# A change to a kernel

A Trainium2 kernel in Tile. Each change is traced through the code before it is run; then its result is given, and at the end why.

## The inputs

From the reference program:

~~~python
D_MODEL = 1024
BATCH = 1
SEQ = 2048
DEPTH = 1
CTX_LEN = 256
GRID_W = 64
EPS = 1e-6
NEG_INF = -1e30
GDN_HEADS = 4
GDN_DK = 128
GDN_DV = 128
GDN_QKV = GDN_HEADS * (2 * GDN_DK + GDN_DV)
GDN_WIDTH = GDN_HEADS * GDN_DV
SHORT_CONV = 5
CHUNK = 64
ATT_HEADS = 8
ATT_KV_HEADS = 2
ATT_GROUP = ATT_HEADS // ATT_KV_HEADS
ATT_HD = 64
ATT_WIDTH = ATT_HEADS * ATT_HD
ATT_KV_WIDTH = ATT_KV_HEADS * ATT_HD
WINDOW = 128
ATT_BLOCK = 128
ROPE_BASE = 10000.0
AXIS_DIM = ATT_HD // 2
STATE_SIZES = (GDN_QKV, 2 * GDN_HEADS, 2 * GDN_HEADS, ATT_KV_WIDTH, ATT_KV_WIDTH)
REST_SIZES = (GDN_WIDTH, ATT_WIDTH, ATT_WIDTH, D_MODEL, D_MODEL)
N_STATE = GDN_QKV + 4 * GDN_HEADS + 2 * ATT_KV_WIDTH
N_IN = N_STATE + GDN_WIDTH + 2 * ATT_WIDTH + 2 * D_MODEL
kernel_name = 'hybrid_gdn_swa_prefix_dit'
_drawn_inputs = setup_inputs
def setup_inputs(seed: int = 0) -> dict:
    key = jax.random.key(seed)
    ks = jax.random.split(key, 18)
    f32 = jnp.float32
    def nrm(k, shape, s):
        return jax.random.normal(k, shape, f32) * s
    x = nrm(ks[0], (BATCH, SEQ, D_MODEL), 1.0)
    c = nrm(ks[1], (BATCH, D_MODEL), 1.0)
    ctx = nrm(ks[2], (BATCH, CTX_LEN, D_MODEL), 1.0)
    c_ctx = nrm(ks[3], (D_MODEL,), 1.0)
    norm_w = 1.0 + nrm(ks[4], (DEPTH, D_MODEL), 0.02)
    w_mod = nrm(ks[5], (DEPTH, D_MODEL, 3 * D_MODEL), 0.5 * D_MODEL ** -0.5)
    b_mod = nrm(ks[6], (DEPTH, 3 * D_MODEL), 0.01)
    w_in = nrm(ks[7], (DEPTH, D_MODEL, N_IN), D_MODEL ** -0.5)
    conv_w = nrm(ks[8], (DEPTH, SHORT_CONV, GDN_QKV), SHORT_CONV ** -0.5)
    a_log = jnp.log(jax.random.uniform(ks[9], (DEPTH, 2, GDN_HEADS), f32, 1.0, 16.0))
    dt = jnp.exp(jax.random.uniform(ks[10], (DEPTH, 2, GDN_HEADS), f32, math.log(1e-3), math.log(1e-1)))
    dt_bias = dt + jnp.log(-jnp.expm1(-dt))
    gdn_norm_w = 1.0 + nrm(ks[11], (DEPTH, GDN_DV), 0.02)
    q_norm_w = 1.0 + nrm(ks[12], (DEPTH, ATT_HD), 0.02)
    k_norm_w = 1.0 + nrm(ks[13], (DEPTH, ATT_HD), 0.02)
    sink = nrm(ks[14], (DEPTH, ATT_HEADS), 0.5)
    w_proj_a = nrm(ks[15], (DEPTH, GDN_WIDTH, D_MODEL), GDN_WIDTH ** -0.5)
    w_proj_b = nrm(ks[16], (DEPTH, ATT_WIDTH, D_MODEL), ATT_WIDTH ** -0.5)
    w_out = nrm(ks[17], (DEPTH, D_MODEL, D_MODEL), D_MODEL ** -0.5)
    return {'x': x, 'c': c, 'ctx': ctx, 'c_ctx': c_ctx, 'norm_w': norm_w, 'w_mod': w_mod,
            'b_mod': b_mod, 'w_in': w_in, 'conv_w': conv_w, 'a_log': a_log, 'dt_bias': dt_bias,
            'gdn_norm_w': gdn_norm_w, 'q_norm_w': q_norm_w, 'k_norm_w': k_norm_w, 'sink': sink,
            'w_proj_a': w_proj_a, 'w_proj_b': w_proj_b, 'w_out': w_out}
def setup_inputs(seed=0):
    import zlib
    import numpy as np
    out = dict(_drawn_inputs(seed))
    spreads = {}
    factors = {'ctx': 7.737,
     'c_ctx': 3.769,
     'norm_w': 8.0,
     'b_mod': 8.0,
     'a_log': 3.843,
     'gdn_norm_w': 8.0,
     'q_norm_w': 8.0,
     'k_norm_w': 8.0,
     'sink': 8.0}
    for name, (base, spread) in spreads.items():
        noise = np.random.default_rng([zlib.crc32(name.encode()), seed]).standard_normal(out[name].shape)
        drawn = base * np.exp(spread * noise) if base else spread * noise
        out[name] = jnp.asarray(drawn.astype(out[name].dtype))
    for name, factor in factors.items():
        out[name] = (out[name] * factor).astype(out[name].dtype)
    return out
~~~

## The kernel

This version passes the check below. Parts that the changes do not touch are left out, as marked.

~~~python
from contextlib import ExitStack, nullcontext
import numpy as np
import concourse.bass as bass
import concourse.tile as tile
from concourse import mybir
F32 = mybir.dt.float32
F32R = mybir.dt.float32r
BF16 = mybir.dt.bfloat16
AF = mybir.ActivationFunctionType
ALU = mybir.AluOpType
AX = mybir.AxisListType
PSUM = bass.MemoryType.PSUM
DRAM = bass.MemoryType.DRAM
L, LC, D = 2048, 256, 1024
KT = D // 128
NB, NCB = L // 128, LC // 128
NC = NB + NCB
# ... lines 18 to 22 left out
def f32(ap):
    return ap.bitcast(F32)
def hybrid(tc, ins, out, dbg=None, upto=9):
    nc = tc.nc
    V, S, G, T = nc.vector, nc.scalar, nc.gpsimd, nc.tensor
# ... lines 28 to 30 left out
def _hybrid(ctx, tc, nc, V, S, G, T, ins, out, dbg, upto):
    dma = nc.sync.dma_start
# ... lines 33 to 38 left out
    def mem(tag):
        if dbg is not None:
            print("MEM", tag, tile.free_sbuf_bytes_per_partition(tc))
    def dump(name, t):
        if dbg is not None and name in dbg:
# ... lines 44 to 64 left out
    glo = pers.tile([128, NC, 8], F32R, name="glo")
    many = lambda nm, n, shape: [dscr(f"{nm}{i}", shape) for i in range(n)]
    Ksp = dscr("Ksp", [2, 2, 128, NC * 128])
    Vsp = dscr("Vsp", [NC, 128, 2, 128])
    Rsp = dscr("Rsp", [NC, 128, 256])
    Qsp = dscr("Qsp", [NB, 128, 8, 128])
    kTsp = dscr("kTsp", [H, 128, NC * 128])
    qTsp = dscr("qTsp", [H, 128, L])
    ksp = dscr("ksp", [NC, 128, H, 128])
    vsp = dscr("vsp", [NC, 128, H, 128])
    Dsp = dscr("Dsp", [NC, 128, H, 128])
    Nsp = [dscr(f"Nsp{d}", [NC, H, 2, 64, 64]) for d in range(2)]
    offsp = [dscr(f"offsp{d}", [NC, 64, H, 64]) for d in range(2)]
    QDsp = dscr("QDsp", [NB, 128, H, 128])
    brT = dscr("brT", [NC, 8, 128])
    Xset = [many(f"Xsp{d}_", 2, [8, H, 2, 64, 64]) for d in range(2)]
# ... lines 81 to 92 left out
    def hpool(name, groups):
        p = tc.tile_pool(name=name, bufs=1, side="right", reuse_waits="tile")
        hpools.append(p)
        p_ = p.__enter__()
# ... lines 97 to 104 left out
    pst = {"left": None, "right": None, "n": 0}
    def psum_phase(side, **banks):
        if pst[side]:
            pst[side][0].__exit__(None, None, None)
            pst[side] = None
        if banks:
            pst["n"] += 1
            pool = tc.tile_pool(name=f"ps{pst['n']}", bufs=1, space=PSUM, side=side, reuse_waits="tile")
            pst[side] = (pool, pool.__enter__(), banks)
            for tag, n in banks.items():
                pst[side][1].tile([128, 1024 if tag == "sc" else 512], F32, name=f"{tag}_", tag=tag, bufs=n)
    def psum(tag, shape, dt=F32, name=None):
        _, p, banks = pst["left" if tag in pst["left"][2] else "right"]
        return p.tile(shape, dt, name=name or tag, tag=tag, bufs=banks[tag])
    def acc(shape, dt=F32, name="acc"):
        return psum("acc", shape, dt, name)
    psum_phase("left", acc=3)
    psum_phase("right", hps=4, kt=1)
    def hsrc(c):
        if c < NCB:
            return hh[4][:, :, c * 128:c * 128 + 128], hl[4][:, :, c * 128:c * 128 + 128]
        b = c - NCB
        o = (b % 4) * 128
        return hh[b // 4][:, :, o:o + 128], hl[b // 4][:, :, o:o + 128]
    def scalars1():
        S.activation(al, al, AF.Exp)
        V.tensor_scalar(al, al, -1.0, None, op0=ALU.mult)
        sh = [128, NC, 8]
        S.activation(beta, bg[:, :, 0:8], AF.Exp, scale=-1.0)
        V.tensor_scalar(beta, beta, 1.0, None, op0=ALU.add)
# ... lines 135 to 137 left out
        V.tensor_tensor(xx, bg[:, :, 8:16], dtb.unsqueeze(1).to_broadcast(sh), op=ALU.add)
        S.activation(e, xx, AF.Abs)
        S.activation(e, e, AF.Exp, scale=-1.0)
        V.tensor_scalar(d, e, 2.0, None, op0=ALU.add)
        V.reciprocal(d, d)
        V.tensor_tensor(e, e, d, op=ALU.mult)
        V.tensor_tensor(d, e, e, op=ALU.mult)
        p = py.tile([128, 512], F32, name="spp", tag="cacc")[:, 0:144].rearrange("p (c n) -> p c n", n=8)
        V.memset(p, 1.0 / 17)
        for n in range(15, 0, -2):
            V.tensor_tensor(p, p, d, op=ALU.mult)
            V.tensor_scalar(p, p, 1.0 / n, None, op0=ALU.add)
        V.tensor_tensor(p, p, e, op=ALU.mult)
        V.tensor_scalar(xx, xx, 0.0, None, op0=ALU.max)
        V.scalar_tensor_tensor(p, p, 2.0, xx, op0=ALU.mult, op1=ALU.add)
        V.tensor_tensor(g, p, al.unsqueeze(1).to_broadcast(sh), op=ALU.mult)
        V.tensor_copy(ghi, g)
        V.tensor_tensor(glo, g, f32(ghi), op=ALU.subtract)
    def decays(pool, matr, c, le, ge):
        dps = psum("gps", [128, H, 128], name="dps")
        n = 0
        for d, m in ((0, le), (1, ge)):
            for gx in (ghi, glo):
# ... lines 161 to 164 left out
                else:
                    (G, V, V)[n].tensor_tensor(gm, f32(gx)[:, c, d * 4:d * 4 + 4].unsqueeze(2).to_broadcast([128, H, 128]),
                                               m.unsqueeze(1).to_broadcast([128, H, 128]), op=ALU.mult)
# ... lines 168 to 172 left out
    def mod_gate(pool, ones):
        for n in range(2):
            cs_ = slice(2 * D + n * 512, 2 * D + n * 512 + 512)
            gacc = pool.tile([128, 512], F32, name="gacc", bufs=1)
            for k in range(KT):
                wm = pool.tile([128, 512], F32, name="wmg", bufs=2)
                dma(wm, ins["w_mod"][0, k * 128:(k + 1) * 128, cs_])
                S.activation(wm if k else gacc, wm, AF.Copy, scale=silc[:, k, 0:1])
                if k:
                    G.tensor_tensor(gacc, gacc, wm, op=ALU.add)
                yield
            yield
# ... lines 185 to 187 left out
            dma(grow, ins["b_mod"][:, cs_])
            V.tensor_tensor(grow, gsum, grow, op=ALU.add)
            V.tensor_scalar(grow, grow, 0.5, None, op0=ALU.mult)
            dma(gsp[:, n * 512:n * 512 + 512], grow)
            yield
    def weights(src, kt, by_act=False):
        wh = wq.tile([128, KT, 128], F32R, name="wh")
        wl = wq.tile([128, KT, 128], F32R, name="wl")
        for k in range(0, kt, 4):
            wr = wq.tile([128, 4, 128], F32, name="wr", bufs=2)
            dma(wr, src[k * 128:(k + 4) * 128].rearrange("(k p) c -> p k c", p=128))
            if by_act:
                S.copy(wh[:, k:k + 4], wr)
            else:
                G.tensor_scalar(wh[:, k:k + 4], wr, 1.0, 1.0, op0=ALU.mult, op1=ALU.mult)
            V.tensor_tensor(wl[:, k:k + 4], wr, f32(wh[:, k:k + 4]), op=ALU.subtract)
        return wh, wl
    ORDER = [8, 9, 10, 11, 4, 5, 6, 7]
    if True:
        px_ = tc.tile_pool(name="p0x", bufs=6, reuse_waits="tile")
        px = px_.__enter__()
        pm_ = tc.tile_pool(name="p0m", bufs=1, side="right", reuse_waits="tile")
        pm = pm_.__enter__()
        rows = pm.tile([40, 128], F32, name="rows")
        for r, n, src in ((0, 8, ins["c"]), (8, 8, ins["c_ctx"].rearrange("(o n) -> o n", o=1)),
                          (16, 8, ins["norm_w"]), (24, 16, ins["b_mod"][:, 0:2 * D])):
# ... lines 214 to 221 left out
        S.activation(ct, cc_, AF.Tanh, scale=0.5)
        V.scalar_tensor_tensor(ct, ct, 1.0, cc_, op0=ALU.add, op1=ALU.mult)
        V.tensor_scalar(silc, ct, 0.5, None, op0=ALU.mult)
        sil4 = pm.tile([128, KT, 4], F32R, name="sil4")
        V.tensor_copy(sil4[:, :, 0:2], silc)
        V.tensor_tensor(sil4[:, :, 2:4], silc, f32(sil4[:, :, 0:2]), op=ALU.subtract)
        sel = pm.tile([4, 2], F32, name="sel")
        V.tensor_tensor(sel, ident[0:4, 0:2], ident[0:4, 2:4], op=ALU.add)
        def load_x(c):
            xt = px.tile([128, D], F32, name="xt")
            src = ins["ctx"][0, c * 128:(c + 1) * 128] if c < NCB else ins["x"][0, (c - NCB) * 128:(c - NCB + 1) * 128]
            dma(xt, src)
            return xt
        def norm_x(c, xt):
            ss = px.tile([128, 2], F32, name="ss")
            for j in range(2):
                junk = px.tile([128, 512], BF16, name="junk", bufs=1)
                xs = xt[:, j * 512:(j + 1) * 512]
                if j == 0:
                    S.activation(junk, xs, AF.Square, scale=D ** -0.5, accum_out=ss[:, j:j + 1])
                else:
                    junk2 = px.tile([128, 512], BF16, name="junk2", bufs=1)
                    V.scalar_tensor_tensor(junk2, xs, 1.0 / D, xs, op0=ALU.mult, op1=ALU.mult, accum_out=ss[:, j:j + 1])
            V.tensor_scalar(ss[:, 0:1], ss[:, 0:1], ss[:, 1:2], EPS, op0=ALU.add, op1=ALU.add)
            rsq(rstd[:, c:c + 1], ss[:, 0:1])
# ... lines 247 to 249 left out
        for j in range(2):
            mps = [psum("acc" if n == 0 else "hps", [4, 512], name=f"mps{n}") for n in range(2)]
            for k in range(KT):
                wm = pm.tile([128, D], F32, name="wm", bufs=7)
                wm_dma = dma(wm, ins["w_mod"][0, k * 128:(k + 1) * 128, j * D:j * D + D])
                wmh = pm.tile([128, D], F32R, name="wmh", bufs=2)
                wml = pm.tile([128, D], F32R, name="wml", bufs=2)
                S.copy(wmh, wm)
                V.tensor_tensor(wml, wm, f32(wmh), op=ALU.subtract)
# ... lines 259 to 262 left out
                if j == 0 and 2 <= k < 2 + NCB:
                    c = k - 2
                    pre.append(load_x(c))
                    norm_x(c, pre[c])
            mrow = pm.tile([4, D], F32, name="mrow", tag="wm", bufs=7)
            for n in range(2):
                (V.tensor_copy if n % 2 else S.copy)(mrow[:, n * 512:n * 512 + 512], mps[n])
# ... lines 270 to 273 left out
            V.tensor_tensor(mt, mtp, bm[:, j * 8:j * 8 + 8].unsqueeze(2).to_broadcast([128, 8, 2]), op=ALU.add)
            if j == 0:
                V.tensor_copy(modB, mt)
            else:
                V.scalar_tensor_tensor(modA, mt, 1.0, nw.unsqueeze(2).to_broadcast([128, KT, 2]), op0=ALU.add, op1=ALU.mult)
        def make_h(xts, hi, lo, cc):
            n = len(xts) * 128
            for k in range(0, KT, 2):
                h32 = px.tile([128, 2, 256], F32, name="h32", bufs=2)
                for i in range(2):
                    ps = psum("hps", [128, 512])
                    for j, xt in enumerate(xts):
# ... lines 286 to 288 left out
                G.tensor_scalar(hi[:, k:k + 2], h32[:, :, :n], 1.0, 1.0, op0=ALU.mult, op1=ALU.mult)
                V.tensor_tensor(lo[:, k:k + 2], h32[:, :, :n], f32(hi[:, k:k + 2]), op=ALU.subtract)
        pm_.__exit__(None, None, None)
        hpool("hB2", [3])
        hpool("hC", [4])
        pa_ = tc.tile_pool(name="p1a", bufs=2, side="right", reuse_waits="tile")
        pa = pa_.__enter__()
        pw_ = tc.tile_pool(name="p1w", bufs=1, side="right", reuse_waits="tile")
        pw = pw_.__enter__()
        make_h(pre, hh[4], hl[4], 1)
        def tm_weights(col, n):
            wh = pw.tile([128, KT, NST], F32R, name="wh", tag="wh")
            wl = pw.tile([128, KT, NST], F32R, name="wl", tag="wl")
            for k in range(KT):
                wr = pw.tile([128, NST], F32, name="wr", tag="wr", bufs=3)
                dma(wr[:, :n], w_in[k * 128:(k + 1) * 128, col:col + n])
                S.copy(wh[:, k, :n], wr[:, :n])
                V.tensor_tensor(wl[:, k, :n], wr[:, :n], f32(wh[:, k, :n]), op=ALU.subtract)
# ... lines 307 to 315 left out
        with tc.issue_after(wm_dma.ins):
            wh, wl = tm_weights(C_ST, NST)
        with tc.issue_after(wm_dma.ins):
            dma(al, ins["a_log"].rearrange("o d h -> o (d h)").to_broadcast([128, 8]))
            dma(dtb, ins["dt_bias"].rearrange("o d h -> o (d h)").to_broadcast([128, 8]))
        def norm_w(pool, nm):
            wn = pool.tile([128, 2, 64], F32, name="wn", bufs=1)
            with tc.issue_after(wm_dma.ins):
                dma(wn[:, 0], ins[nm].to_broadcast([128, 64]))
            x, y = (wn[:, j].rearrange("p (a h f) -> p a h f", a=2, h=2) for j in range(2))
            G.tensor_copy(y[:, :, 0], x[:, :, 1])
            G.tensor_copy(y[:, :, 1], x[:, :, 0])
            return wn
        def qk_norm_rope(pool, bufs, ps, nh, c, wn):
            ps = ps.rearrange("p (h d) -> p h d", d=64)
            sq = pool.tile([128, 4, 64], F32, name="sq", tag="sq", bufs=bufs)
            S.activation(sq[:, :nh], ps, AF.Square)
            ss = pool.tile([128, 4], F32, name="ssn", bufs=bufs)
            V.tensor_reduce(ss[:, :nh], sq[:, :nh], axis=AX.X, op=ALU.add)
            V.tensor_scalar(ss[:, :nh], ss[:, :nh], 1.0 / 64, EPS, op0=ALU.mult, op1=ALU.add)
            rsq(ss[:, :nh], ss[:, :nh])
            xn = pool.tile([128, 4, 64], F32, name="xn", bufs=bufs)[:, :nh]
            V.tensor_tensor(xn, ps, ss[:, :nh].unsqueeze(2).to_broadcast([128, nh, 64]), op=ALU.mult)
            y = xn
            if c < NCB:
                V.tensor_tensor(y, xn, wn[:, 0].unsqueeze(1).to_broadcast([128, nh, 64]), op=ALU.mult)
                return y
            cw = pool.tile([128, 2, 64], F32, name="cw", bufs=bufs)
            with tc.issue_after(wm_dma.ins):
                dma(cw, ins["k_rope"][(c - NCB) * 128:(c - NCB + 1) * 128])
            G.tensor_tensor(cw, cw, wn, op=ALU.mult)
            t2 = pool.tile([128, 4, 64], F32, name="t2", tag="sq", bufs=bufs)[:, :nh]
            halves = lambda t: t.rearrange("p h (a b f) -> p h a b f", a=2, b=2)
            sw = cw[:, 1].rearrange("p (a b f) -> p a b f", a=2, b=2)
            for b in range(2):
                V.tensor_tensor(halves(t2)[:, :, :, b], halves(xn)[:, :, :, 1 - b],
                                sw[:, :, b].unsqueeze(1).to_broadcast([128, nh, 2, 16]), op=ALU.mult)
            G.tensor_tensor(y, xn, cw[:, 0].unsqueeze(1).to_broadcast([128, nh, 64]), op=ALU.mult)
            V.tensor_tensor(y, y, t2, op=ALU.add)
            return y
        def state_pair(c, pss):
            raw = pa.tile([128, 2, 256], F32, name="raw")
            for i, ps in enumerate(pss):
# ... lines 359 to 403 stand in the diff
                        T.transpose(kt[:, h, x], kh[:, h, x].rearrange("p r d -> p (r d)"), identr)
# ... lines 405 to 411 stand in the diff
            S.copy(qh[:, :, 0], y)
            V.tensor_tensor(qh[:, :, 1], y, f32(qh[:, :, 0]), op=ALU.subtract)
            kt = psum("zt", [128, 4, 128], F32R)
            for h in range(4):
                T.transpose(kt[:, h], qh[:, h].rearrange("p x d -> p (x d)"), identr)
            qs = pb.tile([128, 4, 128], F32, name="qs", tag="o")
            S.copy(qs, f32(kt))
            adma(Qsp[c - NCB, :, hv * 4:hv * 4 + 4], qs)
        mem("p1a")
        state_pair(0, [tm_dense(c, wh, wl, NST) for c in range(NCB)])
        for gi in range(8):
            xts = []
            for j in range(2):
                c = NCB + gi * 2 + j
                with tc.issue_after(wm_dma.ins):
                    xts.append(load_x(c))
                norm_x(c, xts[j])
            o = gi % 2 * 256
            make_h(xts, hh[gi // 2][:, :, o:o + 256], hl[gi // 2][:, :, o:o + 256], 0)
            if gi == 7:
                px_.__exit__(None, None, None)
                wq_ = tc.tile_pool(name="wts", bufs=2, reuse_waits="tile")
                wq = wq_.__enter__()
            c = NCB + gi * 2
            state_pair(c, [tm_dense(c + j, wh, wl, NST) for j in range(2)])
        first_w = weights(w_in[:, ORDER[0] * 128:ORDER[0] * 128 + 128], KT)
        pw_.__exit__(None, None, None)
        pa_.__exit__(None, None, None)
    mem("after p1a")
    pers2_ = tc.tile_pool(name="pers2", bufs=1)
    pers2 = pers2_.__enter__()
    mats = pers2.tile([128, 5, 128], F32, name="mats")
    dma(mats, ins["k_mats"][1:6].rearrange("m p c -> p m c"))
    le, ge, gt, lt, ones = (mats[:, j] for j in range(5))
    br = pers2.tile([128, NC, 8], F32, name="br")
    brs = pers2.tile([128, NC, 8], F32, name="brs")
    npre = pers2.tile([128, NC, 8], F32, name="npre")
    suf = pers2.tile([128, NC, 8], F32, name="suf")
    tot = pers2.tile([128, NC, 8], F32, name="tot")
    ssk = pers2.tile([128, NC, H], F32, name="ssk")
    rk2 = pers2.tile([128, NC, H], F32, name="rk2")
    rin = pers2.tile([128, NC, H], F32, name="rin")
    alpha = pers2.tile([128, NB, H], F32, name="alpha")
    cw = pers2.tile([128, 12, 5], F32, name="cw")
# ... lines 456 to 461 left out
    def scalars2(pool):
        for d in range(2):
            V.tensor_tensor(br[:, :, d * 4:d * 4 + 4], beta[:, :, d * 4:d * 4 + 4], rk2, op=ALU.mult)
        for d in range(2):
            gd = g[:, :, d * 4:d * 4 + 4]
            for m, dst in (((le, ge)[d], npre), ((gt, lt)[d], suf), (ones, tot)):
                ps = psum("gps", [128, NC, 4])
# ... lines 469 to 471 left out
        V.tensor_tensor(brs, br, suf, op=ALU.mult)
# ... lines 473 to 478 left out
    psum_phase("right", zt=3, gps=2)
    ev_ = tc.tile_pool(name="ev", bufs=2, reuse_waits="tile")
    ev = ev_.__enter__()
    py_ = tc.tile_pool(name="p1y", bufs=2, reuse_waits="tile")
    py = py_.__enter__()
    pb_ = tc.tile_pool(name="p1b", bufs=2, reuse_waits="tile")
    pb = pb_.__enter__()
    for t in range(5):
        dma(cw[:, :, t], ins["conv_w"][0, t].rearrange("(m p) -> p m", p=128))
    last_conv = [None]
    def conv(y, m, n):
        a = py.tile([128, 512], F32, name="cacc")[:, :n]
        S.activation(a, y[:, 0:n], AF.Copy, scale=cw[:, m, 0:1])
        for t in range(1, 5):
            V.scalar_tensor_tensor(a, y[:, t:t + n], cw[:, m, t:t + 1], a, op0=ALU.mult, op1=ALU.add)
        S.activation(y[:, 0:n], a, AF.Tanh, scale=0.5)
        last_conv[0] = V.scalar_tensor_tensor(a, y[:, 0:n], 1.0, a, op0=ALU.add, op1=ALU.mult)
        return a
    def decay_of(h, c0, nn):
        dt = pb.tile([128, 4, 128], F32, name="dtl", bufs=1)[:, :nn]
# ... lines 499 to 505 left out
    def finish(m, z, c0, n):
        h = m % 4
        nn = n // 128
        b0 = c0 - NCB
# ... lines 510 to 520 left out
        if m < 8:
            dt = decay_of(h, c0, nn)
            for j in range(nn):
                junk = pb.tile([128, 128], BF16, name="junk", bufs=1)
                dst = ssk[:, c0 + j, h:h + 1] if m >= 4 else alpha[:, b0 + j, h:h + 1]
                S.activation(junk, ps[:, j], AF.Square, accum_out=dst)
# ... lines 527 to 535 left out
        if m >= 4:
            st = pb.tile([128, 4, 128], F32, name="st")[:, :nn]
            S.copy(st, ps[:, :nn])
            spill((ksp if m < 8 else vsp)[c0:c0 + nn, :, h], st)
        if 4 <= m < 8:
# ... lines 541 to 544 left out
            S.copy(pt, pps[:, :nn])
            spill_blocks(0, pt, c0, nn, h)
    def qkv(order, after, w=None, beside=()):
        w = w or weights(w_in[:, order[0] * 128:order[0] * 128 + 128], KT)
        beside = iter(beside)
        for mi, m in enumerate(order):
            segs = [(hh[4], hl[4], 0, LC)] if m >= 4 else []
            segs += [(hh[gi], hl[gi], NCB + gi * 4, 512) for gi in range(4)]
            ys = []
            for si, (xh, xl, c0, n) in enumerate(segs):
                ps = acc([128, 512], name="lps")[:, :n]
                fm_dense(ps, w, xh, xl)
                y = py.tile([128, 516], F32, name="y", bufs=4)
                S.copy(y[:, 2:2 + n], ps)
                if c0 <= NCB:
                    V.memset(y[:, 0:2], 0.0)
                else:
                    V.tensor_copy(y[:, 0:2], ys[-1][0][:, 512:514])
                    V.tensor_copy(ys[-1][0][:, 514:516], y[:, 2:4])
                if c0 == 0 or c0 == NCB + 12:
                    V.memset(y[:, n + 2:n + 4], 0.0)
                ys.append((y, c0, n))
                if si == 1:
                    nxt = order[mi + 1] if mi + 1 < len(order) else after
                    wnext = None if nxt is None else weights(w_in[:, nxt * 128:nxt * 128 + 128], KT)
                if si == len(segs) - 1:
                    w = wnext
                    done = [ys[-2], ys[-1]]
                elif c0 > NCB or c0 == 0:
                    done = [ys[-1 if c0 == 0 else -2]]
                else:
                    done = []
                for y_, c_, n_ in done:
                    finish(m, conv(y_, m, n_), c_, n_)
                next(beside, None)
            if 4 <= m < 8:
                sk = ssk[:, :, m % 4]
                G.tensor_scalar(sk, sk, 4 * EPS, 1.0, op0=ALU.add, op1=ALU.mult)
                V.reciprocal(rk2[:, :, m % 4], sk)
                rsq(rin[:, :, m % 4], sk, 1)
            if m < 4:
                aq = alpha[:, :, m]
                G.tensor_scalar(aq, aq, 4 * EPS, 1.0, op0=ALU.add, op1=ALU.mult)
# ... lines 588 to 617 stand in the diff
            col = C_QB + hv * 256
            for k in range(0, KT, 2):
                wr = wq.tile([128, 2, 256], F32, name="wrq", tag="wr")
                dma(wr, w_in[k * 128:(k + 2) * 128, col:col + 256].rearrange("(k p) c -> p k c", p=128))
                G.tensor_scalar(wh[:, k:k + 2], wr, 1.0, 1.0, op0=ALU.mult, op1=ALU.mult)
                V.tensor_tensor(wl[:, k:k + 2], wr, f32(wh[:, k:k + 2]), op=ALU.subtract)
# ... lines 624 to 630 stand in the diff
        for _ in jobs:
            pass
    bs_ = tc.tile_pool(name="base", bufs=1, side="right", reuse_waits="tile")
    bs = bs_.__enter__()
    def runs(chunks):
        out = []
        for i, c in enumerate(chunks):
            if out and c == out[-1][1] + out[-1][2]:
                out[-1][2] += 1
            else:
                out.append([i, c, 1])
        return out
    def base(si, npool, pool, fr, bk):
        n = 8 * len(fr)
        h1 = max(32, n)
        N = npool.tile([128, 64, 64], F32, name="N")
        nb = npool.tile([128, 64], F32, name="nb")
        if n < h1:
            G.memset(N[0:h1], 0.0)
            G.memset(nb[0:h1], 0.0)
        for d, chunks in ((0, fr), (1, bk)):
            for i0, c, k in runs(chunks):
                p0 = d * h1 + i0 * 8
                dma(nb[p0:p0 + 8 * k], brT[c:c + k, d * 4:d * 4 + 4].rearrange("c h (b t) -> c (h b) t", b=2))
                dma(N[p0:p0 + 8 * k], Nsp[d][c:c + k].rearrange("c h b r i -> (c h b) r i"))
        for q in range(4):
            r, w = slice(q * 16, q * 16 + 16), q * 16 + 16
            V.tensor_tensor(N[0:h1, r, 0:w], N[0:h1, r, 0:w],
                            nb[0:h1, 0:w].unsqueeze(1).to_broadcast([h1, 16, w]), op=ALU.mult)
            V.tensor_tensor(N[h1:h1 + n, r, 0:w], N[h1:h1 + n, r, 0:w],
                            nb[h1:h1 + n, r].unsqueeze(2).to_broadcast([n, 16, w]), op=ALU.mult)
        yield 9
        A = N[0:h1 + n]
        for m in range(1, 63):
# ... lines 665 to 667 left out
            V.tensor_tensor(tv, A[:, m + 1:, m].unsqueeze(2).to_broadcast([h1 + n, r, m]),
                            A[:, m, 0:m].unsqueeze(1).to_broadcast([h1 + n, r, m]), op=ALU.mult)
            V.tensor_tensor(A[:, m + 1:, 0:m], A[:, m + 1:, 0:m], tv, op=ALU.add)
            yield 2 * (65 + 1.04 * r * m) / 1e3
        for q in range(4):
            r, w = slice(q * 16, q * 16 + 16), 64 - q * 16
            G.affine_select(A[:, r, q * 16:], A[:, r, q * 16:], pattern=[[1, 16], [-1, w]], base=0,
                            channel_multiplier=0, compare_op=ALU.is_gt, fill=0.0)
        V.memset(A.rearrange("p r c -> p (r c)")[:, ::65], 1.0)
        for d, chunks in ((0, fr), (1, bk)):
            p0 = d * h1
            dma(Xset[d][si].rearrange("c h b r j -> (c h b) (r j)"), N[p0:p0 + n].rearrange("p r j -> p (r j)"))
            for ci, c in enumerate(chunks):
                Xsp[d][c] = Xset[d][si][ci]
        yield 1
    def base4(fr, bk):
# ... lines 684 to 688 left out
        G.memset(nb[0:32], 1.0)
        G.memset(nc_, 1.0)
# ... lines 691 to 694 left out
        G.memset(X, 0.0)
        for q in range(4):
            G.memset(X[q * 32:q * 32 + 32].rearrange("p r s -> p (r s)")[:, 16 * q:16 * q + 976:65], 1.0)
        yield
        for q in range(4):
            r, w = slice(q * 16, q * 16 + 16), q * 16 + 16
            V.tensor_tensor(N[0:32, r, 0:w], N[0:32, r, 0:w], nc_[:, 0:w].unsqueeze(1).to_broadcast([32, 16, w]), op=ALU.mult)
            V.tensor_tensor(N[0:32, r, 0:w], N[0:32, r, 0:w], nb[0:32, r].unsqueeze(2).to_broadcast([32, 16, w]), op=ALU.mult)
        for q in range(1, 4):
            dma(N[q * 32:q * 32 + 32], N[0:32])
        yield
        for m in range(63):
            r, n = 63 - m, m // 4 + 1
            tv = tmp[:, :r * n].rearrange("p (r s) -> p r s", s=n)
            V.tensor_tensor(tv, N[:, m + 1:, m].unsqueeze(2).to_broadcast([128, r, n]),
                            X[:, m, 0:n].unsqueeze(1).to_broadcast([128, r, n]), op=ALU.mult)
            V.tensor_tensor(X[:, m + 1:, 0:n], X[:, m + 1:, 0:n], tv, op=ALU.add)
            if m % 6 == 5:
                yield
        for d, chunks in ((0, fr), (1, bk)):
            for ci, c in enumerate(chunks):
# ... lines 716 to 718 left out
        yield
# ... lines 720 to 724 left out
    def rest_run(ev, job, m, gi):
# ... lines 726 to 729 left out
        S.activation(t, ps, AF.Tanh, scale=0.5)
        if m < 8:
            V.scalar_tensor_tensor(t, t, 1.0, ps, op0=ALU.add, op1=ALU.mult)
# ... lines 733 to 736 left out
    LAT = lambda *cs: [NCB + c for c in cs]
    mem("p1b q")
    pb_.__exit__(None, None, None)
    py_.__exit__(None, None, None)
    psum_phase("right", mg0=1, mg1=1, og=1, gd0=1, gd1=1)
    def gates(ms, gis, beside=(), by_act=False):
        beside = iter(beside)
        job = rest(ev, ms[0], by_act)
        for i, m in enumerate(ms):
            for j, gi in enumerate(gis):
                rest_run(ev, job, m, gi)
                if j == 0:
                    nxt = rest(ev, ms[i + 1], by_act) if i + 1 < len(ms) else None
                    next(beside, None)
            job = nxt
    bs2_ = tc.tile_pool(name="base2", bufs=1, reuse_waits="tile")
    bs2 = bs2_.__enter__()
    with tc.tile_pool(name="gate", bufs=1, reuse_waits="tile") as gp:
        gates(list(range(24)), (2, 3), mod_gate(gp, ones), by_act=True)
    LAST = (LAT(14, 15), LAT(0, 1))
    for si, (fr, bk, np_) in enumerate((([0, 1] + LAT(*range(0, 6)), [0, 1] + LAT(*range(10, 16)), bs),
                                        (LAT(*range(6, 14)), LAT(*range(2, 10)), bs2))):
        with tc.issue_after(last_conv[0].ins):
            for _ in base(si, np_, bs2, fr, bk):
                pass
    last_base = base4(*LAST)
    next(last_base)
    mem("r1a")
    bs_.__exit__(None, None, None)
    hpools.pop().__exit__(None, None, None)
    hpools.pop().__exit__(None, None, None)
# ... lines 768 to 770 left out
    def att_consts(pool):
# ... lines 772 to 774 left out
        vc = pool.tile([128, NCB, 2, 128], F32R, name="vc")
        dma(f32(vc), Vsp[0:NCB].rearrange("c p h x -> p c h x"))
        band = pool.tile([128, 9, 128], F32, name="band", bufs=1)
        G.memset(band, 0.0)
        for j, m in ((0, 6), (2, 7), (5, 6)):
            dma(band[:, j], ins["k_mats"][m])
        band = band.rearrange("p b k -> p (b k)")
        sk = pool.tile([128, 2, 8], F32, name="sk")
        dma(sk[:, 0], ins["sink"].to_broadcast([128, 8]))
        V.tensor_scalar(sk[:, 1], sk[:, 0], -1.0, None, op0=ALU.mult)
        return kc, vc, sk, band
    def attention(pool, big, blocks, cc):
        kc, vc, sk, band = cc
        def queries(n):
# ... lines 789 to 791 left out
            t0 = (NCB + lo_b) * 128
# ... lines 793 to 798 left out
            dma(f32(vw[:, :nw_]), Vsp[NCB + lo_b:NCB + hi_b + 1].rearrange("c p h x -> p c h x"))
            return kw, vw, qT, nw_
        def scores(n, kv, qq):
# ... lines 802 to 805 left out
            for h in range(4):
                ps = psum("sc", [128, 1024])
                o = 512 - W
                hd = kv * 4 + h
                q = qT[:, hd]
                T.matmul(ps[:, o:512], lhsT=q, rhs=kw[:, kv, 0, :W], start=True, stop=False)
                T.matmul(ps[:, o:512], lhsT=q, rhs=kw[:, kv, 1, :W], start=False, stop=True)
                T.matmul(ps[:, 512:768], lhsT=q, rhs=kc[:, kv, 0], start=True, stop=False)
                T.matmul(ps[:, 512:768], lhsT=q, rhs=kc[:, kv, 1], start=False, stop=True)
                s_ = p[:, h, :W + 256]
                b0 = 128 if n == 0 else 640 if n == NB - 1 else 0
                V.tensor_tensor_reduce(s_, ps[:, o:768], band[:, b0:b0 + W + 256], -0.125, sk[:, 1, hd:hd + 1],
                                       ALU.add, ALU.min, sm[:, h, 1:2])
                S.activation(s_, s_, AF.Exp, scale=-1.0, bias=sm[:, h, 1:2], accum_out=sm[:, h, 2:3])
            es = pool.tile([128, 4], F32, name="es")
            V.tensor_tensor(es, sm[:, :, 1], sk[:, 0, kv * 4:kv * 4 + 4], op=ALU.add)
            S.activation(es, es, AF.Exp)
            V.tensor_tensor(es, es, sm[:, :, 2], op=ALU.add)
            V.tensor_scalar(es, es, 2.0, None, op0=ALU.mult)
            V.reciprocal(sm[:, :, 3], es)
            for h in range(4):
                G.tensor_scalar(p[:, h, :W + 256], p[:, h, :W + 256], sm[:, h, 3:4], 1.0, op0=ALU.mult, op1=ALU.mult)
            return p
        def weighted(n, kv, qq, p):
            kw, vw, qT, nw_ = qq
            szb = pool.tile([64, 4, 128], F32, name="szb", bufs=1)
            gate = lambda t: t[n // 4][kv * 2:kv * 2 + 2, :, n % 4 * 128:n % 4 * 128 + 128].rearrange(
# ... lines 833 to 835 left out
            nk = nw_ + NCB
            for kb in range(nk):
# ... lines 838 to 841 left out
                S.copy(ph, pt)
                pl = pool.tile([128, 4, 128], F32R, name="pl")
                V.tensor_tensor(pl, pt, f32(ph), op=ALU.subtract)
                v = vw[:, kb, kv] if kb < nw_ else vc[:, kb - nw_, kv]
                T.matmul(av, lhsT=v, rhs=ph, start=kb == 0, stop=False)
                last = T.matmul(av, lhsT=v, rhs=pl, start=False, stop=kb == nk - 1)
            units_done.append(last.ins)
            t = pool.tile([64, 4, 128], F32, name="avt", bufs=1)
            S.copy(t, av[64:128])
            V.tensor_tensor(t, av[0:64], t, op=ALU.add)
            G.tensor_tensor(t, t, szb, op=ALU.mult)
            dma(gate(ybsp), t)
        units = [(n, kv) for n in blocks for kv in range(2)]
        qs, pr = {}, {}
        def start(i):
            n, kv = units[i]
            if n not in qs:
                qs[n] = queries(n)
            pr[i] = scores(n, kv, qs[n])
# ... lines 861 to 863 left out
        for i, (n, kv) in enumerate(units):
            if i + AHEAD < len(units):
                start(i + AHEAD)
            weighted(n, kv, qs[n], pr.pop(i))
    def in_step(products):
        first = None
        for h in range(H):
            for p in products:
                with tc.issue_after(first.ins) if first else nullcontext():
                    i = p(h)
                first = i
    def merge(pool, cs):
        hs = range(H)
        Xs, offs, tp = [], [], []
        for d, c in enumerate(cs):
            X = pool.tile([128, H, 128], F32, name=f"mx{d}", bufs=2)
            G.memset(X, 0.0)
            if c in LAST[d]:
                x4 = pool.tile([128, 4, H, 16], F32, name="x4")
                for b in range(2):
# ... lines 884 to 886 left out
                    G.tensor_copy(X[bs_, :, bs_].rearrange("p h (s q) -> p h s q", q=4),
# ... lines 888 to 893 left out
            Xs.append(X)
            offs.append(off)
        for d in range(2):
# ... lines 897 to 902 left out
            tp.append(tps)
        brb = [br[:, c, d * 4:d * 4 + 4].unsqueeze(2).to_broadcast([128, H, 64]) for d, c in enumerate(cs)]
        y0, y1 = offs[0], pool.tile([128, H, 64], F32, name="my1")
        W, X = pool.tile([128, H, 128], F32, name="mw", bufs=2), Xs[1]
        S.copy(W, tp[0])
# ... lines 908 to 914 left out
        S.copy(y1[0:64], yps[1][64:128, :, 0:64])
# ... lines 916 to 926 left out
        V.tensor_scalar(gw, gw, 0.5, None, op0=ALU.mult)
        al2 = pool.tile([128, NB, H], F32, name="al2")
        V.tensor_tensor(al2, alpha, alpha, op=ALU.mult)
        V.tensor_scalar(al2, al2, 1.0 / 128, None, op0=ALU.mult)
        return gw, al2
    def finalize(pool, b, o, cs, d):
        gw, al2 = cs
        ss = pool.tile([128, H], F32, name="fss", bufs=2)
# ... lines 935 to 938 left out
        G.tensor_scalar(ss, ss, EPS, 1.0, op0=ALU.add, op1=ALU.mult)
        rsq(ss, ss)
        G.tensor_tensor(ss, ss, alpha[:, b], op=ALU.mult)
        V.tensor_tensor(o, o, ss.unsqueeze(2).to_broadcast([128, H, 128]), op=ALU.mult)
# ... lines 943 to 1050 left out
    with tc.tile_pool(name="scan", bufs=1, side="right", reuse_waits="tile") as scp:
        scl_ = tc.tile_pool(name="scan2", bufs=1, reuse_waits="tile")
# ... lines 1053 to 1117 left out
    al_ = tc.tile_pool(name="attl", bufs=2, reuse_waits="tile")
    al = al_.__enter__()
    ar_ = tc.tile_pool(name="attr", bufs=2, side="right", reuse_waits="tile")
# ... lines 1121 to 1124 left out
    halves = proj_w()
    with tc.tile_pool(name="proj", bufs=2, reuse_waits="tile") as pj:
# ... lines 1127 to 1140 left out
    with tc.tile_pool(name="p4r", bufs=2, side="right", reuse_waits="tile") as pr4, \
            tc.tile_pool(name="p4", bufs=2, reuse_waits="tile") as p4:
        halves = [2 * gi + j for gi in (1, 2, 0, 3) for j in range(2)]
# ... lines 1144 to 1154 left out
        with tc.high_priority(tc.cur_priority - p_last):
            yy = load_half(0)
            for k in range(KT):
                if k < NWO:
                    pool = pr4 if k < 2 else p4
                    woh.append(pool.tile([128, D], F32R, name=f"woh{k}", bufs=1))
                    wol.append(pool.tile([128, D], F32R, name=f"wol{k}", bufs=1))
# ... lines 1162 to 1239 left out
~~~

## The check

Each version is built for the chip and then run in the instruction-level simulator with its race detector on. The run must end, and the outputs must be finite and agree with the reference within bounds. A version can fail by a data race, a semaphore race, a deadlock, NaN or inf, wrong values, a read of memory that it has not written, or a refusal by the build. The simulator fills memory that was never written with NaN and refuses most reads of bytes that still belong to an earlier tile. Tile gives a tile its slot at its first write; tiles of one tag take their slots in the order in which the code first writes them, while other ready work may be reordered; a deadlock over slots is found when the kernel is built.

## Change 1, to the kernel above

~~~diff
--- before.py
+++ after.py
@@ -359,45 +359,50 @@
                 S.copy(bg[:, c + i], ps[:, 0:16])
                 S.copy(raw[:, i], ps[:, 16:272])
             dma(Rsp[c:c + 2].rearrange("c p x -> p c x"), raw)
-        def key_pair(pool, c, wn):
-            raw = pool.tile([128, 2, 256], F32, name="raw")
-            dma(raw, Rsp[c:c + 2].rearrange("c p x -> p c x"))
-            cw = pool.tile([128, 2, 2, 64], F32, name="kcw")
-            if c >= NCB:
-                dma(cw, ins["k_rope"][(c - NCB) * 128:(c - NCB + 2) * 128].rearrange("(c p) x d -> p c x d", p=128))
-                G.tensor_tensor(cw, cw, wn.unsqueeze(1).to_broadcast([128, 2, 2, 64]), op=ALU.mult)
-            pv = raw[:, :, 128:256].rearrange("p c (h d) -> p c h d", d=64)
+        def key_pair(pool, c, wk):
+            raw = Rsp[c:c + 2].rearrange("c p (x h d) -> x p c h d", x=2, h=2)
+            rk, rv = (pool.tile([128, 2, 2, 64], F32, name=nm, tag="xn") for nm in ("rk", "rv"))
+            dma(rk, raw[0])
+            dma(rv, raw[1])
+            cws = []
+            for i in range(2 if c >= NCB else 0):
+                cw = pool.tile([128, 2, 64], F32, name="cw")
+                dma(cw, ins["k_rope"][(c + i - NCB) * 128:(c + i - NCB + 1) * 128])
+                hf = lambda t: t.rearrange("p (a h f) -> p a h f", a=2, h=2)
+                G.tensor_tensor(cw[:, 0], cw[:, 0], wk, op=ALU.mult)
+                for x in range(2):
+                    G.tensor_tensor(hf(cw[:, 1])[:, :, x], hf(cw[:, 1])[:, :, x], hf(wk)[:, :, 1 - x], op=ALU.mult)
+                cws.append(cw)
             vst = pb.tile([128, 2, 2, 2, 64], F32R, name="vst", tag="st")
-            S.copy(vst[:, :, :, 0], pv)
-            V.tensor_tensor(vst[:, :, :, 1], pv, f32(vst[:, :, :, 0]), op=ALU.subtract)
+            S.copy(vst[:, :, :, 0], rv)
+            V.tensor_tensor(vst[:, :, :, 1], rv, f32(vst[:, :, :, 0]), op=ALU.subtract)
             dma(Vsp[c:c + 2].rearrange("c p h x -> p c (h x)"), f32(vst.rearrange("p c h x d -> p c (h x d)")))
-            xk = raw[:, :, 0:128].rearrange("p c (h d) -> p c h d", d=64)
-            sq = pool.tile([128, 2, 2, 64], F32, name="sq", tag="sq")
-            S.activation(sq, xk, AF.Square)
-            ss = pool.tile([128, 4], F32, name="ssn")
+            sq = pool.tile([128, 2, 2, 64], F32, name="ksq", tag="sq")
+            S.activation(sq, rk, AF.Square)
+            ss = pool.tile([128, 4], F32, name="kss", tag="ssn")
             V.tensor_reduce(ss, sq.rearrange("p c h d -> p (c h) d"), axis=AX.X, op=ALU.add)
             V.tensor_scalar(ss, ss, 1.0 / 64, EPS, op0=ALU.mult, op1=ALU.add)
             rsq(ss, ss)
-            V.tensor_tensor(xk, xk, ss.rearrange("p (c h) -> p c h", c=2).unsqueeze(3).to_broadcast([128, 2, 2, 64]),
+            V.tensor_tensor(rk, rk, ss.rearrange("p (c h) -> p c h", c=2).unsqueeze(3).to_broadcast([128, 2, 2, 64]),
                             op=ALU.mult)
-            yield
             if c < NCB:
-                V.tensor_tensor(xk, xk, wn[:, 0].unsqueeze(1).unsqueeze(1).to_broadcast([128, 2, 2, 64]), op=ALU.mult)
+                V.tensor_tensor(rk, rk, wk.unsqueeze(1).unsqueeze(1).to_broadcast([128, 2, 2, 64]), op=ALU.mult)
             else:
-                t2 = pool.tile([128, 2, 2, 64], F32, name="t2", tag="sq")
-                for i in range(2):
+                t2 = pool.tile([128, 2, 2, 64], F32, name="kt2", tag="sq")
+                for i, cw in enumerate(cws):
                     halves = lambda t: t[:, i].rearrange("p h (a b f) -> p h a b f", a=2, b=2)
-                    sw = cw[:, i, 1].rearrange("p (a b f) -> p a b f", a=2, b=2)
-                    for b in range(2):
-                        V.tensor_tensor(halves(t2)[:, :, :, b], halves(xk)[:, :, :, 1 - b],
-                                        sw[:, :, b].unsqueeze(1).to_broadcast([128, 2, 2, 16]), op=ALU.mult)
-                G.tensor_tensor(xk, xk, cw[:, :, 0].unsqueeze(2).to_broadcast([128, 2, 2, 64]), op=ALU.mult)
-                V.tensor_tensor(xk, xk, t2, op=ALU.add)
+                    sw = cw[:, 1].rearrange("p (a b f) -> p a b f", a=2, b=2)
+                    for x in range(2):
+                        V.tensor_tensor(halves(t2)[:, :, :, x], halves(rk)[:, :, :, 1 - x],
+                                        sw[:, :, x].unsqueeze(1).to_broadcast([128, 2, 2, 16]), op=ALU.mult)
+                for i, cw in enumerate(cws):
+                    G.tensor_tensor(rk[:, i], rk[:, i], cw[:, 0].unsqueeze(1).to_broadcast([128, 2, 64]), op=ALU.mult)
+                V.tensor_tensor(rk, rk, t2, op=ALU.add)
             for i in range(2):
                 kh = pb.tile([128, 2, 2, 2, 64], F32R, name="kh", tag="st")
-                S.copy(kh[:, :, 0], xk[:, i].unsqueeze(2).to_broadcast([128, 2, 2, 64]))
-                V.tensor_tensor(kh[:, :, 1, 0], xk[:, i], f32(kh[:, :, 0, 0]), op=ALU.subtract)
-                V.tensor_copy(kh[:, :, 1, 1], f32(kh[:, :, 1, 0]))
+                S.copy(kh[:, :, 0], rk[:, i].unsqueeze(2).to_broadcast([128, 2, 2, 64]))
+                V.tensor_tensor(kh[:, :, 1, 0], rk[:, i], f32(kh[:, :, 0, 0]), op=ALU.subtract)
+                S.copy(kh[:, :, 1, 1], f32(kh[:, :, 1, 0]))
                 kt = psum("zt", [128, 2, 2, 128], F32R, name="kt")
                 for h in range(2):
                     for x in range(2):
@@ -405,7 +410,6 @@
                 ks = pb.tile([128, 2, 2, 128], F32, name="ks", tag="o")
                 S.copy(ks, f32(kt))
                 dma(Ksp[:, :, :, (c + i) * 128:(c + i + 1) * 128].rearrange("h x p t -> p h x t"), ks)
-            yield
         def q_block(pool, c, hv, ps, wn):
             y = qk_norm_rope(pool, 2, ps, 4, c, wn)
             qh = pb.tile([128, 4, 2, 64], F32R, name="qh", tag="st")
@@ -588,30 +592,25 @@
                 rsq(aq, aq)
                 G.tensor_scalar(aq, aq, 0.5 * 128 ** -0.5, 1.0, op0=ALU.mult, op1=ALU.mult)
     mem("p1b")
-    def beside_kv():
-        dc_ = tc.tile_pool(name="decay", bufs=1, side="right", reuse_waits="tile")
-        dc = dc_.__enter__()
+    dc_ = tc.tile_pool(name="decay", bufs=1, side="right", reuse_waits="tile")
+    dc = dc_.__enter__()
+    def all_decays():
         matr = ev.tile([128, 4, 128], F32R, name="matr", tag="rt")[:, 0:2]
         V.tensor_copy(matr, mats[:, 2:4])
         scalars1()
         for c in range(NC):
             decays(dc, matr, c, le, ge)
             yield
-        dc_.__exit__(None, None, None)
-        with tc.tile_pool(name="keys", bufs=1, side="right", reuse_waits="tile") as kp:
-            wn = norm_w(kp, "k_norm_w")
-            for c in range(0, NC, 2):
-                for _ in key_pair(kp, c, wn):
-                    yield
-            mem("p1b kv")
-    jobs = beside_kv()
-    qkv(ORDER, None, first_w, jobs)
-    for _ in jobs:
-        pass
+    qkv(ORDER, None, first_w, all_decays())
     scalars2(pb)
+    mem("p1b kv")
+    dc_.__exit__(None, None, None)
     hpools.pop().__exit__(None, None, None)
     def q_pass(pool):
+        wk = pool.tile([128, 64], F32, name="wk", bufs=1)
+        dma(wk, ins["k_norm_w"].to_broadcast([128, 64]))
         wn = norm_w(pool, "q_norm_w")
+        keys = iter(range(0, NC, 2))
         for hv in range(2):
             wh = pool.tile([128, KT, 256], F32R, name="qwh", bufs=1)
             wl = pool.tile([128, KT, 256], F32R, name="qwl", bufs=1)
@@ -624,7 +623,10 @@
             for c in range(NCB, NC):
                 q_block(pool, c, hv, tm_dense(c, wh, wl, 256), wn)
                 if c % 2 == 1:
+                    if c % 4 == 1:
+                        key_pair(pool, next(keys), wk)
                     yield
+        key_pair(pool, next(keys), wk)
     with tc.tile_pool(name="q_pass", bufs=2, side="right", reuse_waits="tile") as pq:
         jobs = q_pass(pq)
         qkv([0, 1, 2, 3], None, None, jobs)
~~~

### Trace

1. Hunks in order.
- Hunk 1: `key_pair` loads `rk` and `rv` ([128,2,2,64] F32, tag "xn") from `Rsp`, takes two `cw` tiles, builds the swapped weight from `wk`, allocates `ksq`/`kt2` on "sq" and `kss` on "ssn", drops a `yield`, and moves one F32R copy from VectorE to ScalarE.
- Hunk 2: the last `yield` goes, so `key_pair` is now a plain function.
- Hunk 3: pool "decay" opens at top level and closes after `scalars2`. Pool "keys" and the draining loop `for _ in jobs` go. `wk` [128,64] and the iterator `keys` are new in `q_pass`.
- Hunk 4: `key_pair` is called inside the q loop and once after it, in pool "q_pass" (`bufs=2`).

2. Is `all_decays` run to the end without the draining loop? `ORDER` has 8 entries, all `m >= 4`, so each has 5 segments: 40 calls of `next(beside, None)`. The generator yields NC = 18 times. Call 1 runs `scalars1()` and c=0, call 18 runs c=17, call 19 exhausts it. Decays for c are traced at the same call as before. With `m = 8` first, the first `decay_of` comes at `m = 4`, after 20 calls, so all 18 decays precede it.

3. Pool order on the right side. `dc_` enters before `qkv` and exits before `hpools.pop().__exit__`, so the stack order holds. The pool "decay" now covers the span that "keys" used to take; no two pools are added together. `scalars2` reads `beta`, `g` and `rk2`, written in call 1 and at `4 <= m < 8`.

4. Count of `key_pair` calls. `range(NCB, NC)` is 2..17. `c % 4 == 1` holds at 5, 9, 13, 17: four per `hv`, eight in all, plus the final call. `range(0, NC, 2)` has 9 values, so `next(keys)` never runs dry. Keys 0, 2, 4, 6 fall in hv=0, keys 8, 10, 12, 14 in hv=1, key 16 last. `q_pass` yields 16 times; `qkv([0,1,2,3])` has 4 × 4 = 16 calls of `next`. The final call is therefore reached only by the printed `for _ in jobs: pass`, which follows and does reach it. `Ksp` and `Vsp` are complete in trace order before `att_consts` reads `Vsp[0:NCB]`.

5. The new loads. `Rsp` is [NC,128,256]; `"c p (x h d) -> x p c h d"` with x=2, h=2 gives d=64. `raw[0]` is columns 0:128, the old `xk`; `raw[1]` is 128:256, the old `pv`. The runs are 512 contiguous bytes, F32 to F32, issued from the sync queue. `state_pair` wrote every pair, c=0 and c=2..16, earlier.

6. Slots of "xn". The tag has 2 slots, each 1024 bytes per partition for both shapes (2·2·64·4 and 4·64·4). Could `rk` and `rv` wait on something that needs them? At c=5, `rk` takes the slot of the c=4 `xn` and `rv` that of the c=5 `xn`. Those are released after `S.copy(qh[:, :, 0], y)` and the subtract, which need only "st" slots of work traced earlier. Inside `key_pair` exactly two "xn" tiles are live. At c=6 `xn` needs one slot: `rv` frees after the `vst` writes, `rk` after the second `kh`; both depend only on work traced earlier. No cycle forms.

7. Slots of "cw". Both sites use the name "cw" in `pool` with 2 buffers and shape [128,2,64]. `key_pair` holds two at once, which equals the slot count. The earlier `cw` of `q_block` frees after `G.tensor_tensor(y, xn, cw[:, 0]...)`, which needs nothing of `key_pair`. The next q block's `cw` waits for `G.tensor_tensor(rk[:, i], rk[:, i], cw[:, 0]...)`, whose inputs were all traced earlier. For key 0 the range is empty and no `cw` is taken. The outer name `cw` of the conv weights is untouched, since the assignment is local to `key_pair`.

8. Slots of "sq", "ssn", "st", "o", "zt". `ksq` is released after `tensor_reduce`; `kt2` takes the other slot. `kss` is [128,4] as `ssn`. On "st" (2 slots): `vst` frees after the `Vsp` store, `kh` i=0 takes the second slot, `kh` i=1 waits for `vst` or `kh` 0. Because `key_pair` no longer yields, no tile of it stays live across `finish`. `kt` is 2·2·128·4 = 2048 bytes, one bank of "zt" (3 banks), each `kt` its own tile.

9. Values of the rope table. Old: `cw[:, :, 0] *= wn[:, 0]`, `cw[:, :, 1] *= wn[:, 1]`, with `y[:, :, 0] = x[:, :, 1]` and `y[:, :, 1] = x[:, :, 0]`. New: `cw[:, 0] *= wk`, and half x of `cw[:, 1]` times half 1−x of `wk`. With a=2, h=2, f=16, half 0 of axis 0 (elements 0..15) meets `wk` 16..31, as `wn[:, 1]` held. Rows: key 16, i=1 gives (16+1−2)·128 = 1920 to 2048, the last block of L.

10. Order of rotation. All four `t2` writes read `rk` before either GpSimd multiply overwrites `rk[:, i]`; the two loops are separate, so the swapped halves come from the unscaled value. Tile orders the write after those reads. All of `t2` is written (i=0,1; x=0,1) before `V.tensor_tensor(rk, rk, t2, op=ALU.add)`. The context branch multiplies by `wk`, equal to the old `wn[:, 0]`.

11. Operand legality. GpSimd operands `cw`, `wk`, `rk` are all SBUF, start at partition 0, at most two free dims. The VectorE operands with two SBUF inputs all start at partition 0, so the quadrant hang in the Trainium skill, "VectorE: DVE Perf Modes", has no instruction to start it. `S.copy(kh[:, :, 1, 1], f32(kh[:, :, 1, 0]))` is ScalarE, F32 view in, F32R out, the form of `S.copy(vst[:, :, :, 0], rv)`; source elements 128..191 and destination 192..255 per head are disjoint. It reads what the VectorE subtract wrote, a tracked dependency on the tile. `wk` is written by its DMA before the first read at c=5.

12. GpSimd neighbours. `cw[:, 0]` and both halves of `cw[:, 1]` are separate bytes, and each core reads only its own partitions, so the cross-core hazard of the Trainium skill, "GPSIMD Engine Reference", does not apply.

13. Space in "q_pass". New: `wk`, 256 bytes per partition. Tags "xn", "sq", "ssn", "cw" keep their sizes; "st" and "o" in `pb` already held these tiles. The reuse of tags points to tight SBUF, but the total cannot be formed from the printed lines. `scalars2` now runs beside "decay"; its tile lines are left out.

14. Weighing. No fault was found that is certain. The possible ones are a space refusal over 256 bytes and a slot deadlock under reordering. The riskiest new access is the pair `rk`, `rv` filling both slots of "xn"; it is closed by the release of the earlier `xn` at `V.tensor_tensor(qh[:, :, 1], y, f32(qh[:, :, 0]), op=ALU.subtract)`, which needs nothing from `key_pair`. The forecast is a pass.

Verdict before the run: it passes the check (chance of passing: 77 in 100).

### Result

The version passed the check. It also gave the right result on a Trainium2 chip.

## Why change 1 passed

A near version deadlocked:

~~~text
DeadlockException: Deadlock detected!
Tile cw_5167 (needed by I-5168, InstDMACopy from kernel.py::345) is waiting for a slot of tag 'cw' (without tag= or offset=, a tile's tag is its name) of pool 'q_pass' (bufs=2); all of that tag's slots are held by cw_5015, cw_5020.
Tile wrq_6106 (needed by I-6107, InstDMACopy from kernel.py::622) is waiting for a slot of tag 'wr' of pool 'wts' (bufs=2); all of that tag's slots are held by wrq_6098, wrq_6102.
Tile qwh_6096 (needed by I-6100, InstTensorScalarPtr from kernel.py::623) is waiting for a slot of tag 'qwh' (without tag= or offset=, a tile's tag is its name) of pool 'q_pass' (bufs=1); all of that tag's slots are held by qwh_4505.
[cut]
~~~

From that version to this one:

~~~diff
--- before.py
+++ after.py
@@ -386,5 +386,4 @@
             V.tensor_tensor(rk, rk, ss.rearrange("p (c h) -> p c h", c=2).unsqueeze(3).to_broadcast([128, 2, 2, 64]),
                             op=ALU.mult)
-            yield
             if c < NCB:
                 V.tensor_tensor(rk, rk, wk.unsqueeze(1).unsqueeze(1).to_broadcast([128, 2, 2, 64]), op=ALU.mult)
@@ -412,5 +411,4 @@
                 S.copy(ks, f32(kt))
                 dma(Ksp[:, :, :, (c + i) * 128:(c + i + 1) * 128].rearrange("h x p t -> p h x t"), ks)
-            yield
         def q_block(pool, c, hv, ps, wn):
             y = qk_norm_rope(pool, 2, ps, 4, c, wn)
@@ -613,5 +611,5 @@
         dma(wk, ins["k_norm_w"].to_broadcast([128, 64]))
         wn = norm_w(pool, "q_norm_w")
-        keys = (step for c in range(0, NC, 2) for step in key_pair(pool, c, wk))
+        keys = iter(range(0, NC, 2))
         for hv in range(2):
             wh = pool.tile([128, KT, 256], F32R, name="qwh", bufs=1)
@@ -626,8 +624,8 @@
                 q_block(pool, c, hv, tm_dense(c, wh, wl, 256), wn)
                 if c % 2 == 1:
-                    next(keys, None)
+                    if c % 4 == 1:
+                        key_pair(pool, next(keys), wk)
                     yield
-        for _ in keys:
-            yield
+        key_pair(pool, next(keys), wk)
     with tc.tile_pool(name="q_pass", bufs=2, side="right", reuse_waits="tile") as pq:
         jobs = q_pass(pq)
~~~

`key_pair` shares four two-slot tags with `q_block` in "q_pass" (`bufs=2`): "cw", "xn", "sq" and "ssn". For `c >= NCB` it takes both "cw" slots through `cw = pool.tile([128, 2, 64], F32, name="cw")`, the name that `qk_norm_rope` also uses, and both "xn" slots through `rk`, `rv`.

The rule, from the check and the message: tiles of one tag are first written in code order, and a tile waits until a holder is released after its last access. The plain call `key_pair(pool, next(keys), wk)` traces every reader of both `cw` tiles before the next `q_block` asks for one.

The near version kept a `yield` ahead of the rope branch, so `next(keys, None)` left both `cw` tiles written with their readers untraced while two q blocks followed. The message shows cw_5167 waiting for tag 'cw', held by cw_5015 and cw_5020, which are that pair: their numbers lie five apart, as one tile, one DMA and three GpSimd multiplies per pass of the `cws` loop give. Their release needs the `t2` writes. `kt2` on "sq" is first written after the `sq` and `t2` tiles of those q blocks, and the first block's `t2` write reads its own `cw` through `sw`. That closes the cycle. The `wrq_6106` and `qwh_6096` waits likely follow from it, since `qwh_4505` is read by the stalled q blocks. Tile found this while building, so no program reached a chip.

The trace in hindsight. Step 7 decided it: `key_pair` holds both "cw" slots, and the next q block's `cw` waits only on work traced earlier; step 8 named the removed `yield`, though only for tiles live across `finish`, not across the next q blocks. Step 13 rested on left-out lines (pool totals, the tiles of `scalars2`); the build settles that the 256 bytes of `wk` fit. Steps 2 and 6 passed over the unprinted bodies of `decay_of` and `tm_dense`, and step 5 took the `Rsp` shape from its declaration and the column split from the old `xk` and `pv` slices, both printed. The pass settles the slot deadlock doubt of step 14, and the chip run bears out the F32R copy on ScalarE in step 11.

To carry over. When a helper moves into another helper's pool and shares its tags or tile names, count how many slots of each tag it holds at every `yield`. If it holds all `bufs` slots while the other helper allocates that tag, check whether the readers that release them wait on the other helper's tiles.
